# A change to a kernel

A Trainium2 kernel in Tile. Each change is traced through the code before it is run; then its result is given, and at the end why.

## The inputs

From the reference program:

~~~python
D_MODEL = 1024
BATCH = 1
SEQ = 1024
DEPTH = 2
MIX_WIDTH = D_MODEL
A_WIDTH = MIX_WIDTH // 2
B_WIDTH = MIX_WIDTH - A_WIDTH
A_HEADS = 4
A_V_HEAD = A_WIDTH // A_HEADS
A_QK_HEAD = A_V_HEAD // 2
B_HEAD = 64
B_Q_HEADS = B_WIDTH // B_HEAD
B_KV_HEADS = 2
B_REP = B_Q_HEADS // B_KV_HEADS
GRID_W = 64
ROPE_THETA = 10000.0
NUM_BUCKETS = 32
MAX_DISTANCE = 128
Q_BLOCK = 128
EPS = 1e-6
SPLIT_SIZES = [A_WIDTH, A_WIDTH, A_WIDTH, A_WIDTH,
               B_WIDTH, B_KV_HEADS * B_HEAD, B_KV_HEADS * B_HEAD, B_WIDTH]
IN_COLS = sum(SPLIT_SIZES)
SPLIT_POINTS = [int(v) for v in np.cumsum(SPLIT_SIZES)[:-1]]
D_MIX = D_MODEL
A_WIDTH_2 = D_MIX // 2
A_GROUPS = 8
A_GDIM = A_WIDTH_2 // A_GROUPS
CHUNK = 128
B_HEADS = 8
HEAD_DIM = (D_MIX - A_WIDTH_2) // B_HEADS
B_WIDTH_2 = B_HEADS * HEAD_DIM
IDX_HEADS = 8
IDX_DIM = HEAD_DIM
TOPK_MAX = 256
LN_EPS = 1e-5
ALPHA = (2.0 * DEPTH) ** 0.25
BETA = (8.0 * DEPTH) ** -0.25
D_IN = sum(SPLITS)
_drawn_inputs = setup_inputs
def setup_inputs(seed=0):
    out = dict(first_inputs(seed))
    for name, value in second_inputs(seed + 1).items():
        if name != "x":
            out[name + "_2"] = value
    return out
def setup_inputs(seed=0):
    import zlib
    import numpy as np
    out = dict(_drawn_inputs(seed))
    spreads = {}
    factors = {'q_norm_g': 8.0,
     'k_norm_g': 8.0,
     'v_norm_g_2': 31.692,
     'v_norm_b_2': 29.407,
     'b_spatial_2': 8.0}
    for name, (base, spread) in spreads.items():
        noise = np.random.default_rng([zlib.crc32(name.encode()), seed]).standard_normal(out[name].shape)
        drawn = base * np.exp(spread * noise) if base else spread * noise
        out[name] = __import__('jax').numpy.asarray(drawn.astype(out[name].dtype))
    for name, factor in factors.items():
        out[name] = (out[name] * factor).astype(out[name].dtype)
    return out
~~~

## The kernel

This version passes the check below. Parts that the changes do not touch are left out, as marked.

~~~python
import math
from collections import deque
from contextlib import ExitStack
import numpy as np
import concourse.bass as bass
import concourse.tile as tile
from concourse import mybir
from concourse._compat import with_exitstack
F32 = mybir.dt.float32
F32R = mybir.dt.float32r
I32 = mybir.dt.int32
AF = mybir.ActivationFunctionType
ALU = mybir.AluOpType
AX = mybir.AxisListType
PSUM = bass.MemoryType.PSUM
DRAM = bass.MemoryType.DRAM
D = 1024
S = 1024
KT = 8
# ... lines 20 to 27 stand in the diff
NEG = -1.0e30
BIG = 3.0e38
N_COLS = 3328
GW = 1920
GP = 2112
MM = 216
# ... lines 34 to 37 left out
def run_all(gen):
    for _ in gen:
        pass
def merge(primary, primary_cost, filler, filler_cost):
    done_p = done_f = 0.0
    ratio = filler_cost / max(primary_cost, 1.0)
    alive = filler is not None
    for c in primary:
        done_p += c
        while alive and done_f < done_p * ratio:
            try:
                done_f += next(filler)
            except StopIteration:
                alive = False
    if alive:
        run_all(filler)
class Kern:
    def __init__(self, ctx, tc, a, out):
# ... lines 56 to 61 stand in the diff
        self.ps_s = P(name="ps_s", bufs=2, space=PSUM)
        self.ps_b = P(name="ps_b", bufs=4, space=PSUM)
        self.dram = P(name="dram", bufs=1, space=DRAM)
# ... lines 65 to 75 stand in the diff
        return self.ps_s.tile([128, 1024], F32, tag="w", name=name)
    def rstd(self, v, n):
        nc = self.nc
        V = nc.vector
        y = self.st(n, name="rs_y")
        t = self.st(n, name="rs_t")
        vh = self.st(n, name="rs_v")
        V.tensor_scalar(y.bitcast(I32), v.bitcast(I32), -0.5, 1597463007.0, op0=ALU.mult, op1=ALU.add)
        V.tensor_scalar(vh, v, -0.5, None, op0=ALU.mult)
        for _ in range(3):
            V.tensor_tensor(t, y, y, op=ALU.mult)
            V.tensor_tensor(t, t, vh, op=ALU.mult)
            V.scalar_tensor_tensor(y, t, 1.5, y, op0=ALU.add, op1=ALU.mult)
        return y
    def split_pool(self, hi, lo, src):
        self.nc.gpsimd.tensor_scalar(hi, src, 1.0, 1.0, op0=ALU.mult, op1=ALU.mult)
        self.nc.gpsimd.tensor_tensor(lo, src, hi.bitcast(F32), op=ALU.subtract)
    def constants(self):
        nc, a = self.nc, self.a
        self.ident = self.consts.tile([128, 128], F32, name="ident")
# ... lines 96 to 100 left out
    def constants_late(self):
        nc, a = self.nc, self.a
        self.cos_a = self.block.tile([128, NT, 32], F32, name="cos_a")
        self.sin_a = self.block.tile([128, NT, 32], F32, name="sin_a")
# ... lines 105 to 120 left out
        nc.vector.tensor_reduce(sm, pr, axis=AX.X, op=ALU.add)
# ... lines 122 to 124 left out
        self.subg = []
# ... lines 126 to 152 left out
    def weights(self, wsrc, chunks):
        nc = self.nc
        raws, parts = {}, {}
        def load(i):
            c0, n = chunks[i]
            raws[i] = self.slot([128, KT, n], name="w_raw")
            nc.sync.dma_start(raws[i], wsrc[:, c0:c0 + n].rearrange("(k p) c -> p k c", p=128))
        def split(i):
            c0, n = chunks[i]
            hi = self.slot([128, KT, n], F32R, name="w_hi")
            lo = self.slot([128, KT, n], F32R, name="w_lo")
# ... lines 164 to 177 left out
    def project(self, wget, i, n, consume):
        nc = self.nc
        hi, lo = wget(i)
        for half in range(2):
            sl = slice(half * 512, half * 512 + 512)
            ps = self.bank(name="proj")
            for kt in range(KT):
                nc.tensor.matmul(ps[0:n], hi[:, kt, :], self.h_hi[kt][:, sl], start=kt == 0, stop=False)
                nc.tensor.matmul(ps[0:n], hi[:, kt, :], self.h_lo[kt][:, sl], start=False, stop=False)
                nc.tensor.matmul(ps[0:n], lo[:, kt, :], self.h_hi[kt][:, sl], start=False, stop=kt == KT - 1)
                if kt % 2 == 1:
                    if kt == KT - 1:
                        consume(half, ps)
                    yield 6 * MM
                    self.run_post()
    def later(self, steps, fn):
        self.post.append([steps, fn])
# ... lines 195 to 203 left out
    def put_q(self, qs, sl, ps, scale):
        nc = self.nc
        for c, (h, o) in enumerate(((slice(0, 64), slice(64, 128)), (slice(64, 128), slice(0, 64)))):
            nc.scalar.activation(qs[c][h, sl], ps[h], AF.Copy, scale=scale)
            nc.vector.scalar_tensor_tensor(qs[c][o, sl], ps[h], scale, qs[c].bitcast(F32)[h, sl],
                                           op0=ALU.mult, op1=ALU.subtract)
    def put_k(self, kd, kl, sl, ps):
        nc = self.nc
        for c, (h, o) in enumerate(((slice(0, 64), slice(64, 128)), (slice(64, 128), slice(0, 64)))):
            nc.scalar.activation(kd[c][h, sl], ps[h], AF.Copy)
            nc.scalar.activation(kd[c][o, sl], ps[h], AF.Copy)
            if isinstance(kl, list):
                nc.vector.tensor_tensor(kl[c][h, sl], ps[h], kd[c].bitcast(F32)[h, sl], op=ALU.subtract)
                nc.vector.tensor_tensor(kl[c][o, sl], ps[h], kd[c].bitcast(F32)[h, sl], op=ALU.subtract)
            else:
                nc.vector.tensor_tensor(kl[h, sl], ps[h], kd[c].bitcast(F32)[h, sl], op=ALU.subtract)
    def to_tokens(self, src, put):
        nc = self.nc
        for j in range(2):
            b = self.bank(name="tok").rearrange("p (t f) -> p t f", t=4)
            for i in range(4):
                t = 4 * j + i
                nc.tensor.transpose(b[:, i, :], src[:, t * 128:(t + 1) * 128], self.ident)
            put(j, b)
    def keep_raw(self, name):
        nc = self.nc
        raw = self.slot([128, S], name=name)
        def consume(half, ps):
            nc.scalar.copy(raw[:, half * 512:half * 512 + 512], ps)
        return raw, consume
    def gate_chunk(self, gate, scale=None):
        nc = self.nc
        def consume(half, ps):
            sl = slice(half * 512, half * 512 + 512)
            th = self.md([128, 512], name="th", tag="th")
            nc.scalar.activation(th, ps, AF.Tanh, scale=0.5)
            nc.vector.scalar_tensor_tensor(gate[:, sl], th, 1.0, ps, op0=ALU.add, op1=ALU.mult)
            if scale is not None:
                nc.gpsimd.tensor_scalar(gate[:, sl], gate[:, sl], scale, 1.0, op0=ALU.mult, op1=ALU.mult)
        return consume
# ... lines 244 to 247 left out
    def h_first(self, xt, t, g):
        nc = self.nc
        h = self.slot([128, D], name="nr_h")
        ss = self.st(1)
        nc.scalar.activation(h, xt, AF.Square, accum_out=ss)
        v = self.st(1)
        nc.vector.tensor_scalar(v, ss, 1.0 / D, EPS, op0=ALU.mult, op1=ALU.add)
        r = self.rstd(v, 1)
        nc.vector.tensor_scalar(h, xt, r, None, op0=ALU.mult)
        ts = slice(t * 128, t * 128 + 128)
        for j in range(2):
            b = self.bank(name="hT").rearrange("p (k f) -> p k f", k=4)
            for i in range(4):
                kt = 4 * j + i
                nc.tensor.transpose(b[:, i, :], h[:, kt * 128:kt * 128 + 128], self.ident)
            for i in range(4):
                kt = 4 * j + i
                gk = g[:, kt:kt + 1]
                nc.scalar.activation(self.h_hi[kt][:, ts], b[:, i, :], AF.Copy, scale=gk)
                nc.vector.scalar_tensor_tensor(self.h_lo[kt][:, ts], b[:, i, :], gk,
                                               self.h_hi[kt].bitcast(F32)[:, ts], op0=ALU.mult, op1=ALU.subtract)
# ... lines 269 to 330 stand in the diff
        yield from self.project(wget, i0, 128, consume)
        s.kd = [self.slot([128, S], F32R, name="g_kd") for _ in range(2)]
        s.kl = [self.slot([128, S], F32R, name="g_kl") for _ in range(2)]
        self.later(2, lambda: self.rope_rows(l, raw_k, self.kg[l], lambda sl, b: self.put_k(s.kd, s.kl, sl, b)))
        raw_v, consume = self.keep_raw("g_vT")
        yield from self.project(wget, i0 + 1, 128, consume)
        s.v = [self.slot([128, NT, 128], F32R, name="g_v") for _ in range(2)]
        def v_tok(j, b):
            js = slice(4 * j, 4 * j + 4)
            for g in range(2):
                hi, lo = s.v[g][:, js, 0:64], s.v[g][:, js, 64:128]
                nc.scalar.copy(hi, b[:, :, g * 64:g * 64 + 64])
                nc.vector.tensor_tensor(lo, b[:, :, g * 64:g * 64 + 64], hi.bitcast(F32), op=ALU.subtract)
        self.later(2, lambda: self.to_tokens(raw_v, v_tok))
    def proj_gqa(self, l, u, wget, i0):
        raw_q, consume = self.keep_raw("g_qT")
        yield from self.project(wget, i0, 128, consume)
        u.qs = [self.slot([128, S], F32R, name="g_q0"), self.slot([128, S], F32R, name="g_q1")]
        self.later(2, lambda: self.rope_rows(l, raw_q, self.qg[l], lambda sl, b: self.put_q(u.qs, sl, b, 0.125)))
        u.gate = self.slot([128, S], name="g_g")
        yield from self.project(wget, i0 + 1, 128, self.gate_chunk(u.gate))
        self.flush_post()
    def scores(self, ps, q, qrows, kd, kl, qb, n):
        nc = self.nc
        qc = slice(qb * 128, qb * 128 + 128)
        for c0 in range(0, n, 512):
            c = slice(c0, min(c0 + 512, n))
            nc.tensor.matmul(ps[:, c], q[:, qc], kd[:, c], start=True, stop=False)
            nc.tensor.matmul(ps[:, c], q[qrows, qc], kl[qrows, c], start=False, stop=True)
# ... lines 360 to 370 left out
    def attn_gqa(self, l, j, u, s, y_dram):
        nc = self.nc
        g = j // 2
        rows = (slice(0, 64), slice(64, 128))
        items = [(p, h, b) for p in range(4) for h in range(2) for b in range(2)]
        P, PT, Y = {}, {}, {}
        def stage_a(i):
# ... lines 378 to 380 left out
            nm, r = self.st(1), self.st(1)
            nc.vector.tensor_reduce(nm, ps, axis=AX.X, op=ALU.max, negate=True)
            pt = P[i] = self.slot([128, S], name="g_p")
            nc.scalar.activation(pt, ps, AF.Exp, bias=nm, accum_out=r)
            ri = self.st(1)
            nc.vector.reciprocal(ri, r)
            nc.gpsimd.tensor_scalar(pt, pt, ri, 0.5, op0=ALU.mult, op1=ALU.mult)
        def stage_b(i):
# ... lines 389 to 392 left out
            hi, lo = PT[p, h]
            self.flip(P.pop(i), 8, hi, lo, slice(b * 128, b * 128 + 128))
        def stage_c(i):
            p, h, b = items[i]
            hi, lo = PT.pop((p, h))
            po = self.bank(name="g_o")
# ... lines 399 to 408 left out
            if h == 1:
                ps = slice(p * 256, p * 256 + 256)
                nc.gpsimd.tensor_tensor(y, y, u.gate[:, ps], op=ALU.mult)
# ... lines 412 to 414 left out
        for i in range(n + 4):
            if i < n:
                stage_a(i)
                yield 4 * MM
            if 0 <= i - 2 < n:
                stage_b(i - 2)
                yield 8 * 107
            if 0 <= i - 3 < n and items[i - 3][2] == 1:
                stage_c(i - 3)
                yield 16 * 109
# ... lines 425 to 431 stand in the diff
        P, PT, C = {}, {}, {}
# ... lines 433 to 455 stand in the diff
            P[i] = pt[0]
        def stage_b(i):
            p, b = items[i]
# ... lines 459 to 461 left out
            hi, lo = PT[p]
            self.flip(P.pop(i), 8, hi, lo, slice(b * 128, b * 128 + 128))
        def stage_c(i):
            p, b = items[i]
# ... lines 466 to 475 stand in the diff
            nc.scalar.activation(sq, po, AF.Square)
            C[p] = (o, sq)
        def stage_d(i):
            p, b = items[i]
            o, sq = C[p]
            ps = self.bank(name="d_ss")
            for k in range(2):
                nc.tensor.matmul(ps[:, 2 * k:2 * k + 2], sq[:, 128 * k:128 * k + 128], self.ones2,
                                 start=True, stop=True)
            v = self.st(2)
            nc.vector.tensor_scalar(v, ps[:, 0:4].rearrange("p (k two) -> p k two", two=2)[:, :, 0],
                                    1.0 / 128, EPS, op0=ALU.mult, op1=ALU.add)
            r = self.rstd(v, 2)
            dh = self.md([128, 256], F32R, name="d_dh")
# ... lines 490 to 508 left out
        for i in range(n + 6):
            if i < n:
                stage_a(i)
                yield 8 * MM
            if 0 <= i - 2 < n:
                stage_b(i - 2)
                yield 8 * 107
            if 0 <= i - 3 < n and items[i - 3][1] == 1:
                stage_c(i - 3)
                yield 24 * 109
            if 0 <= i - 4 < n and items[i - 4][1] == 1:
                stage_d(i - 4)
                yield 400
            if 0 <= i - 5 < n and items[i - 5][1] == 1:
                stage_e(i - 5)
                yield 2 * 109
# ... lines 525 to 547 stand in the diff
        banks = []
        for c in range(2):
            cs = slice(c * 512, c * 512 + 512)
            b = self.bank(name="out")
            for kt in range(KT):
                nc.tensor.matmul(b, hi[:, kt, :], self.wo_hi[kt][:, cs], start=kt == 0, stop=False)
                nc.tensor.matmul(b, hi[:, kt, :], self.wo_lo[kt][:, cs], start=False, stop=False)
                nc.tensor.matmul(b, lo[:, kt, :], self.wo_hi[kt][:, cs], start=False, stop=kt == KT - 1)
            banks.append(b)
        return banks
    def out_first(self, l, y_dram, x_src, x_dst, next_h):
        nc, a = self.nc, self.a
        pg = self.slot([128, D], name="pg")
        nc.sync.dma_start(pg, bcast(a["post_norm_g"][l], D))
        ys = {t: self.load_y(y_dram, t) for t in range(2)}
        pend = None
        for t in range(NT):
# ... lines 565 to 570 left out
            ss = self.st(2)
# ... lines 572 to 574 left out
            nc.vector.tensor_tensor(v, ss[:, 0:1], ss[:, 1:2], op=ALU.add)
            nc.vector.tensor_scalar(v, v, 1.0 / D, EPS, op0=ALU.mult, op1=ALU.add)
            r = self.rstd(v, 1)
            for c in range(2):
                cs = slice(c * 512, c * 512 + 512)
# ... lines 580 to 584 left out
            pend = (t, xn)
        next_h(*pend)
    def first_layer(self, l, y_dram):
        a = self.a
# ... lines 589 to 595 stand in the diff
        wget = self.weights(w, chunks)
        self.post = []
        unit = [Ctx() for _ in range(8)]
        s = Ctx()
        PJ = 48 * MM
        def proj(k):
            if k < 4:
                return self.proj_diff(l, k, unit[k], wget, 4 * k), 4 * PJ
            def both():
                if k == 4:
# ... lines 606 to 611 stand in the diff
            return self.attn_gqa(l, k - 4, unit[k], s, y_dram), 16 * (4 * MM + 856) + 8 * 16 * 109
# ... lines 613 to 622 stand in the diff
        V = nc.vector
        self.cs_dram = [self.dram.tile([128, S], F32, name="cos2_d"), self.dram.tile([128, S], F32, name="sin2_d")]
        pi_ = self.slot([128, S], I32, name="pos_i")
        nc.sync.dma_start(pi_, bass.AP(tensor=a["positions_2"].tensor, offset=a["positions_2"].offset,
                                       ap=[[0, 128], [1, S]]))
        fs = self.block.tile([128, 2], F32, name="freq")
        nc.sync.dma_start(fs, a["freq"])
        ang = self.slot([128, S], name="ang")
        V.tensor_copy(ang, pi_)
        V.tensor_scalar(ang, ang, fs[:, 0:1], None, op0=ALU.mult)
        C1, C2 = 6.28125, 1.935307179586477e-3
        c2a = float(np.float32(np.round(C2 * 2.0 ** 22) / 2.0 ** 22))
        c2b = float(C2 - c2a)
        magic = 12582912.0
        for i, quarter in enumerate((0.25, 0.0)):
            n = self.slot([128, S], name="turns")
            V.tensor_scalar(n, ang, 1.0 / (2.0 * math.pi), quarter, op0=ALU.mult, op1=ALU.add)
            V.tensor_scalar(n, n, magic, None, op0=ALU.add)
            V.tensor_scalar(n, n, -magic, None, op0=ALU.add)
            r = self.slot([128, S], name="angr")
            V.scalar_tensor_tensor(r, n, -C1, ang, op0=ALU.mult, op1=ALU.add)
            V.scalar_tensor_tensor(r, n, -c2a, r, op0=ALU.mult, op1=ALU.add)
            V.scalar_tensor_tensor(r, n, -c2b, r, op0=ALU.mult, op1=ALU.add)
            if quarter:
                V.tensor_scalar(r, r, math.pi / 2, None, op0=ALU.add)
            else:
                V.tensor_scalar(r, r, fs[:, 1:2], None, op0=ALU.mult)
# ... lines 650 to 656 stand in the diff
        nc.sync.dma_start(c, a["c_2"][0].rearrange("(k p) -> p k", p=128))
        th = self.block.tile([128, KT], F32, name="c_th")
# ... lines 659 to 665 stand in the diff
                    w = self.slot([128, D], name="m_w")
                    nc.sync.dma_start(w, a["w_ada_2"][l, kt * 128:kt * 128 + 128, third * D:third * D + D])
                    if kt == 0:
# ... lines 669 to 675 stand in the diff
                row = self.slot([1, D], name="m_b")
# ... lines 677 to 683 stand in the diff
                    nc.tensor.matmul(b, self.ones_r, hi[:, cs], start=True, stop=False)
                    nc.tensor.matmul(b, self.ones_r, lo[:, cs], start=False, stop=True)
                    nc.vector.tensor_tensor(row[:, cs], row[:, cs], b[0:1], op=ALU.add)
                nc.sync.dma_start(self.mod_dram[l][third:third + 1, :], row)
    def constants_second(self):
        nc, a = self.nc, self.a
        self.cmask = self.block.tile([128, 256], F32, name="cmask")
# ... lines 691 to 693 left out
        self.zero_one = self.block.tile([128, 1], F32, name="zero_one")
# ... lines 695 to 706 left out
    def h_second(self, xt, t, scale, shift):
# ... lines 708 to 712 left out
        for j in range(2):
# ... lines 714 to 717 left out
            for i in range(4):
                kt = 4 * j + i
                x = self.md([128, 128], name="h2T", tag="h2T")
                nc.scalar.activation(x, b[:, i, :], AF.Identity, scale=scale[:, kt:kt + 1], bias=shift[:, kt:kt + 1])
                self.split_pool(self.h_hi[kt][:, ts], self.h_lo[kt][:, ts], x)
    def rope_cols(self, ps, sl, n, out):
        nc = self.nc
        sw = self.md([128, 512], name="sw", tag="th")
        for b in range(0, n, 64):
            nc.scalar.copy(sw[b:b + 32], ps[b + 32:b + 64])
            nc.scalar.copy(sw[b + 32:b + 64], ps[b:b + 32])
        nc.vector.tensor_tensor(out, ps[0:n], self.cos2[0:n, sl], op=ALU.mult)
        nc.gpsimd.tensor_tensor(sw[0:n], sw[0:n], self.sin2[0:n, sl], op=ALU.mult)
        nc.vector.tensor_tensor(out, out, sw[0:n], op=ALU.add)
# ... lines 732 to 738 stand in the diff
    def key_chunk(self, kd, kl, rest):
        nc = self.nc
# ... lines 741 to 747 stand in the diff
                nc.vector.tensor_tensor(kl[o, sl], r[0:64], kd.bitcast(F32)[0:64, sl], op=ALU.subtract)
        return consume
    def index_scores(self, qb, qi, ki, kil, wi):
        nc = self.nc
        n = 128 * (qb + 1)
        rows = (slice(0, 64), slice(64, 128))
        sc = self.slot([128, n], name="i_sc")
        for h in range(8):
            ps = self.wide("i_s")
            self.scores(ps, qi[h // 2][h % 2], rows[h % 2], ki, kil, qb, n)
            rl = self.slot([128, n], name="i_r")
            nc.scalar.activation(rl, ps[:, 0:n], AF.Relu)
            if h == 0:
                nc.vector.tensor_scalar(sc, rl, wi[:, qb, 0:1], None, op0=ALU.mult)
            else:
                nc.vector.scalar_tensor_tensor(sc, rl, wi[:, qb, h:h + 1], sc, op0=ALU.mult, op1=ALU.add)
        nc.vector.tensor_tensor(sc[:, n - 128:n], sc[:, n - 128:n], self.cmask[:, 128:256], op=ALU.add)
        return sc
    def top_masks(self, scs):
        nc = self.nc
        V = nc.vector
        qbs = sorted(scs)
        m = len(qbs)
        best = self.block.tile([128, 8], I32, name="tk_best")
        cand = self.block.tile([128, 8], I32, name="tk_cand")
        cnt = self.block.tile([128, 8], F32, name="tk_cnt")
        pred = self.block.tile([128, 8], I32, name="tk_pred")
        junk = self.slot([128, S], name="tk_junk")
        V.memset(best, -1)
        for bit in range(31, -1, -1):
            mask = -1 if bit == 31 else 1 << bit
            V.tensor_scalar(cand[:, 0:m], best[:, 0:m], mask, None, op0=ALU.bitwise_xor)
            for i, qb in enumerate(qbs):
                n = 128 * (qb + 1)
                V.tensor_scalar(junk[:, 0:n], scs[qb], cand.bitcast(F32)[:, i:i + 1], None, op0=ALU.is_ge,
                                op1=ALU.add, accum_out=cnt[:, i:i + 1])
                yield n / 0.96 + 130
            V.tensor_scalar(pred[:, 0:m], cnt[:, 0:m], TOPK - 0.5, None, op0=ALU.is_ge)
            V.copy_predicated(best[:, 0:m], pred[:, 0:m], cand[:, 0:m])
            yield 250
        for i, qb in enumerate(qbs):
            n = 128 * (qb + 1)
            sc, thr = scs[qb], best.bitcast(F32)[:, i:i + 1]
            need = self.st(1)
            V.tensor_scalar(junk[:, 0:n], sc, thr, None, op0=ALU.is_gt, op1=ALU.add, accum_out=need)
# ... lines 793 to 803 left out
    def sgu_weights(self, l):
        nc, a = self.nc, self.a
        raw = self.slot([128, 8, 128], name="ws_raw")
        nc.sync.dma_start(raw, a["w_spatial_2"][l].rearrange("g t s -> t g s"))
        nc.gpsimd.affine_select(raw, raw, pattern=[[0, 8], [-1, 128]], base=0, channel_multiplier=1,
                                compare_op=ALU.is_ge, fill=0.0)
        self.ws_hi = self.slot([128, 8, 128], F32R, name="ws_hi")
        self.ws_lo = self.slot([128, 8, 128], F32R, name="ws_lo")
        def put(j, b):
            js = slice(4 * j, 4 * j + 4)
            nc.scalar.copy(self.ws_hi[:, js, :], b)
            nc.vector.tensor_tensor(self.ws_lo[:, js, :], b, self.ws_hi.bitcast(F32)[:, js, :], op=ALU.subtract)
        self.to_tokens(raw.rearrange("p g s -> p (g s)"), put)
        self.bs = self.block.tile([128, 8], F32, name="b_s", tag="b_s")
        nc.sync.dma_start(self.bs, a["b_spatial_2"][l].rearrange("g t -> t g"))
    def sgu_rows(self, l, vt, stats):
        nc, a = self.nc, self.a
        mv = self.block.tile([128, NT, 2], F32, name="v_mv", tag="v_mv")
        for t in range(NT):
            nc.vector.bn_aggr(mv[:, t, :], stats[:, t].rearrange("p j s -> p (j s)"))
# ... lines 824 to 831 stand in the diff
        for j in range(4):
            x = vt[j]
            js = slice(j * 128, j * 128 + 128)
            for t in range(NT):
                nc.vector.tensor_scalar(x[:, t, :], x[:, t, :], mv[:, t, 0:1], r[:, t:t + 1],
                                        op0=ALU.subtract, op1=ALU.mult)
            nc.gpsimd.tensor_tensor(x, x, gb[:, None, js].to_broadcast([128, NT, 128]), op=ALU.mult)
            nc.gpsimd.tensor_tensor(x, x, bb[:, None, js].to_broadcast([128, NT, 128]), op=ALU.add)
            hi = self.slot([128, NT, 128], F32R, name="vn_hi")
            lo = self.slot([128, NT, 128], F32R, name="vn_lo")
            self.split_pool(hi, lo, x)
            mx = self.slot([128, NT, 128], name="mixed")
# ... lines 844 to 853 left out
    def proj_sgu(self, l, wget, i0, y_dram):
# ... lines 855 to 858 left out
        for j in range(4):
            raw, consume = self.keep_raw("vT")
# ... lines 861 to 869 left out
        for j in range(4):
            gate = self.slot([128, S], name="za")
# ... lines 872 to 886 left out
    def proj_keys(self, u, wget, i0):
        nc = self.nc
        u.kd = self.slot([128, S], F32R, name="s_kd")
        u.kl = self.slot([128, S], F32R, name="s_kl")
        raw = self.slot([64, S], name="s_vT")
# ... lines 892 to 903 left out
        u.qs = [self.slot([128, S], F32R, name="s_q0"), self.slot([128, S], F32R, name="s_q1")]
        yield from self.project(wget, i0, 128, self.q_chunk(u.qs))
        u.gate = self.slot([128, S], name="s_g")
        yield from self.project(wget, i0 + 1, 128, self.gate_chunk(u.gate))
        self.flush_post()
    def attn_sparse(self, hp, u, s, masks, y_dram):
        nc = self.nc
        rows = (slice(0, 64), slice(64, 128))
        items = [(p, h, b) for p in range(4) for h in range(2) for b in range(2)]
        P, PT, Y = {}, {}, {}
        def stage_a(i):
            p, h, b = items[i]
            qb = 2 * p + b
# ... lines 917 to 919 left out
            nm, r = self.st(1), self.st(1)
# ... lines 921 to 923 left out
            pt = P[i] = self.slot([128, n], name="s_p")
            nc.scalar.activation(pt, ps[:, 0:n], AF.Exp, bias=nm, scale=-1.0, accum_out=r)
            ri = self.st(1)
            nc.vector.reciprocal(ri, r)
            nc.gpsimd.tensor_scalar(pt, pt, ri, 0.5, op0=ALU.mult, op1=ALU.mult)
        def stage_b(i):
# ... lines 930 to 934 left out
            hi, lo = PT[p, h]
            self.flip(P.pop(i), 2 * p + b + 1, hi, lo, slice(b * 128, b * 128 + 128))
        def stage_c(i):
            p, h, b = items[i]
            hi, lo = PT.pop((p, h))
            po = self.bank(name="s_o")
# ... lines 941 to 968 left out
    def second_layer(self, l, y_dram):
        nc, a = self.nc, self.a
        chunks = [(3200, 72)] + [(2688 + 128 * j, 128) for j in range(4)]
# ... lines 972 to 977 left out
        wget = self.weights(a["w_in_2"][l], chunks)
# ... lines 979 to 982 left out
        ki = self.slot([128, S], F32R, name="i_kd")
        kil = self.slot([128, S], F32R, name="i_kl")
        wr = self.slot([8, S], name="i_wT")
        wi = self.block.tile([128, NT, 8], F32, name="i_w", tag="i_w")
        def rest(sl, ps):
            nc.scalar.copy(wr[:, sl], ps[64:72])
        run_all(self.project(wget, 0, 72, self.key_chunk(ki, kil, rest)))
        def w_tok():
            b = self.bank(name="i_wt")
            for t in range(NT):
                nc.tensor.transpose(b[:, 8 * t:8 * t + 8], wr[:, t * 128:t * 128 + 128], self.ident[0:8, 0:8])
            nc.vector.tensor_scalar(wi.rearrange("p t h -> p (t h)"), b[:, 0:64], 8.0 ** -0.5, None, op0=ALU.mult)
        self.later(2, w_tok)
        qi = []
        for j in range(4):
            qi.append([self.slot([128, S], F32R, name="i_q0"), self.slot([128, S], F32R, name="i_q1")])
            run_all(self.project(wget, 1 + j, 128, self.q_chunk(qi[j])))
        self.flush_post()
        scs = {qb: self.index_scores(qb, qi, ki, kil, wi) for qb in range(2, NT)}
        unit = [Ctx() for _ in range(4)]
        s = Ctx()
        def middle():
            yield from self.proj_sgu(l, wget, 5, y_dram)
            yield from self.proj_keys(s, wget, 17)
            yield from self.proj_pair(unit[0], wget, 18)
        merge(middle(), 15 * 48 * MM, self.top_masks(scs), 205000.0)
        for hp in range(4):
            g = self.attn_sparse(hp, unit[hp], s, scs, y_dram)
# ... lines 1011 to 1017 stand in the diff
        nc.sync.dma_start(gate, bcast(self.mod_dram[l][2], D))
        nc.sync.dma_start(lg, bcast(a["ln_g_2"][l], D))
        nc.sync.dma_start(lb, bcast(a["ln_b_2"][l], D))
        ys = {t: self.load_y(y_dram, t) for t in range(2)}
        pend = None
        for t in range(NT):
            xt = self.slot([128, D], name="xres2")
            nc.sync.dma_start(xt, x_src[t * 128:t * 128 + 128, :])
            banks = self.out_tile(ys.pop(t))
            if t + 2 < NT:
                ys[t + 2] = self.load_y(y_dram, t + 2)
            xn = self.slot([128, D], name="xn2")
            for c in range(2):
                cs = slice(c * 512, c * 512 + 512)
# ... lines 1032 to 1043 left out
def tile_two_blocks(ctx, tc, a, out, dbg=None):
# ... lines 1045 to 1048 left out
    with tc.tile_pool(name="block1", bufs=1) as k.block:
        g = k.col_gain(a["pre_norm_g"][0], "pre_g0")
        k.new_h()
        for t in range(NT):
            xt = k.slot([128, D], name="x_in")
# ... lines 1054 to 1064 stand in the diff
                g = k.col_gain(a["pre_norm_g"][l + 1], f"pre_g{l + 1}")
                nh = lambda t, xn, g=g: k.h_first(xn, t, g)
            else:
                sh, sc = k.col_gain(k.mod_dram[0][0], "shift0"), k.col_gain(k.mod_dram[0][1], "scale0")
                nh = lambda t, xn, sc=sc, sh=sh: k.h_second(xn, t, sc, sh)
            k.out_first(l, y_dram, x, x_new, nh)
            x = x_new
    with tc.tile_pool(name="block2", bufs=1) as k.block:
        k.constants_second()
        for l in range(DEPTH):
            y_dram = k.dram.tile([D, S], F32, name=f"y2_{l}")
            k.second_layer(l, y_dram)
            if l + 1 < DEPTH:
                x_new = k.dram.tile([S, D], F32, name=f"x2_{l}")
                k.new_h()
                sh, sc = k.col_gain(k.mod_dram[1][0], "shift1"), k.col_gain(k.mod_dram[1][1], "scale1")
# ... lines 1081 to 1086 left out
def shape_constants():
    c = {"ident": np.eye(128, dtype=np.float32)}
    rows = np.repeat(np.arange(16, dtype=np.float32), 64)
# ... lines 1090 to 1120 left out
~~~

## The check

Each version is built for the chip and then run in the instruction-level simulator with its race detector on. The run must end, and the outputs must be finite and agree with the reference within bounds. A version can fail by a data race, a semaphore race, a deadlock, NaN or inf, wrong values, a read of memory that it has not written, or a refusal by the build. The simulator fills memory that was never written with NaN and refuses most reads of bytes that still belong to an earlier tile. Tile gives a tile its slot at its first write; tiles of one tag take their slots in the order in which the code first writes them, while other ready work may be reordered; a deadlock over slots is found when the kernel is built. The race detector takes semaphore waits and drains, with what follows from them, as order. Queue order serves between TensorE's matmuls and transposes, except in the row-tile case below; on another engine it does not order a compute instruction's write after an earlier compute instruction's read, whatever the distance. It also counts as data races, when nothing orders them, two engines on one PSUM bank and 32-partition quadrant, reads included; two matmuls from different row tiles of one tiling mode into one bank and quadrant; and two Pool instructions in which different Q7 cores both read or both write the same 16 partitions, the cores being counted from each operand's start partition. A wait on an engine's compute instruction covers its earlier compute instructions. Most reads of SBUF or PSUM bytes last written under another tensor's name are refused, padding included.

## Change 1, to the kernel above

~~~diff
--- before.py
+++ after.py
@@ -20,8 +20,9 @@
 NT = 8
 DEPTH = 2
 EPS = 1e-6
-N_SLOTS = 43
-MID_BUFS = {"md": 8, "y": 3, "th": 3, "h2T": 4, "ro": 2, "vg": 1, "vb": 1}
+N_SLOTS = 39
+N_PAIRS = 3
+MID_BUFS = {"md": 7, "y": 3, "th": 4, "h2T": 2}
 LN_EPS = 1e-5
 ALPHA = (2.0 * DEPTH) ** 0.25
 TOPK = 256
@@ -56,6 +57,7 @@
         self.tc, self.nc, self.a, self.out = tc, tc.nc, a, out
         P = lambda **k: ctx.enter_context(tc.tile_pool(**k))
         self.slots = P(name="slots", bufs=N_SLOTS)
+        self.pairs = P(name="pairs", bufs=N_PAIRS)
         self.consts = P(name="consts", bufs=1)
         self.small = P(name="small", bufs=24)
         self.mid = P(name="mid", bufs=4)
@@ -65,11 +67,12 @@
         self.block = None
     def slot(self, shape, dt=F32, name="slot"):
         return self.slots.tile(shape, dt, tag="s", name=name)
+    def pair(self, shape, dt=F32, name="pair"):
+        return self.pairs.tile(shape, dt, tag="p", name=name)
     def st(self, n, dt=F32, name="st"):
         return self.small.tile([128, n], dt, tag="st", name=name, padded_shape=[128, 16])
     def md(self, shape, dt=F32, name="md", tag="md"):
-        pool = self.mid if tag in ("md", "y", "th", "h2T") else self.block
-        return pool.tile(shape, dt, tag=tag, name=name, bufs=MID_BUFS[tag])
+        return self.mid.tile(shape, dt, tag=tag, name=name, bufs=MID_BUFS[tag])
     def bank(self, shape=(128, 512), name="bank"):
         return self.ps_b.tile(list(shape), F32, tag="b", name=name)
     def wide(self, name="wide"):
@@ -269,62 +272,73 @@
     def new_h(self):
         self.h_hi = [self.slot([128, S], F32R, name="h_hi") for _ in range(KT)]
         self.h_lo = [self.slot([128, S], F32R, name="h_lo") for _ in range(KT)]
+    def with_side(self, gen, cost, side, n):
+        done = taken = 0
+        for c in gen:
+            yield c
+            done += c
+            while taken < n * done / cost:
+                taken += 1
+                next(side, None)
     def proj_diff(self, l, hd, u, wget, i0):
         nc = self.nc
-        u.qs = [self.slot([128, S], F32R, name="d_q0"), self.slot([128, S], F32R, name="d_q1")]
-        yield from self.project(wget, i0, 128, lambda half, ps: self.put_q(
-            u.qs, slice(half * 512, half * 512 + 512), ps, 0.125))
+        raw, consume = self.keep_raw("d_vT")
+        yield from self.project(wget, i0, 128, consume)
+        u.v = self.pair([128, NT, 256], F32R, name="d_v")
+        def v_tok(j, b):
+            v = u.v[:, 4 * j:4 * j + 4, :]
+            nc.scalar.copy(v[:, :, 0:128], b)
+            nc.vector.tensor_tensor(v[:, :, 128:256], b, v.bitcast(F32)[:, :, 0:128], op=ALU.subtract)
+        self.later(2, lambda: self.to_tokens(raw, v_tok))
+        u.gate = self.slot([128, S], name="d_g")
+        yield from self.project(wget, i0 + 1, 128, self.gate_chunk(u.gate, self.subg[l]))
         u.kd = [self.slot([128, S], F32R, name="d_k0"), self.slot([128, S], F32R, name="d_k1")]
         u.kl = self.slot([128, S], F32R, name="d_kl")
-        yield from self.project(wget, i0 + 1, 128, lambda half, ps: self.put_k(
+        yield from self.project(wget, i0 + 2, 128, lambda half, ps: self.put_k(
             u.kd, u.kl, slice(half * 512, half * 512 + 512), ps))
-        raw, consume = self.keep_raw("d_vT")
-        yield from self.project(wget, i0 + 2, 128, consume)
-        u.v = [self.slot([128, 4, 256], F32R, name="d_v0"), self.slot([128, 4, 256], F32R, name="d_v1")]
-        def v_tok(j, b):
-            nc.scalar.copy(u.v[j][:, :, 0:128], b)
-            nc.vector.tensor_tensor(u.v[j][:, :, 128:256], b, u.v[j].bitcast(F32)[:, :, 0:128], op=ALU.subtract)
-        self.later(2, lambda: self.to_tokens(raw, v_tok))
-        u.gate = self.slot([128, S], name="d_g")
-        yield from self.project(wget, i0 + 3, 128, self.gate_chunk(u.gate, self.subg[l]))
+        u.qs = [self.slot([128, S], F32R, name="d_q0"), self.slot([128, S], F32R, name="d_q1")]
+        yield from self.project(wget, i0 + 3, 128, lambda half, ps: self.put_q(
+            u.qs, slice(half * 512, half * 512 + 512), ps, 0.125))
         self.flush_post()
     def rope_rows(self, l, raw, g, done):
         nc = self.nc
         qt = self.slot([128, NT, 128], name="r_q")
         sq = self.slot([128, NT, 128], name="r_sq")
+        ta = self.slot([128, NT, 2, 32], name="r_ta")
+        q4 = qt.rearrange("p t (h d) -> p (t h) d", d=64)
+        qp = qt.rearrange("p t (h i two) -> p t h i two", h=2, two=2)
+        op = sq.rearrange("p t (h i two) -> p t h i two", h=2, two=2)
         def take(j, b):
             nc.scalar.copy(qt[:, 4 * j:4 * j + 4, :], b)
             nc.scalar.activation(sq[:, 4 * j:4 * j + 4, :], b, AF.Square)
-        self.to_tokens(raw, take)
-        q4 = qt.rearrange("p t (h d) -> p (t h) d", d=64)
-        ss = self.st(16)
-        nc.vector.tensor_reduce(ss, sq.rearrange("p t (h d) -> p (t h) d", d=64), axis=AX.X, op=ALU.add)
-        v = self.st(16)
-        nc.vector.tensor_scalar(v, ss, 1.0 / 64, EPS, op0=ALU.mult, op1=ALU.add)
-        r = self.rstd(v, 16)
-        nc.vector.tensor_tensor(q4, q4, r[:, :, None].to_broadcast([128, 16, 64]), op=ALU.mult)
-        nc.gpsimd.tensor_tensor(q4, q4, g[:, None, :].to_broadcast([128, 16, 64]), op=ALU.mult)
-        o = sq
-        qp = qt.rearrange("p t (h i two) -> p t h i two", h=2, two=2)
-        op = o.rearrange("p t (h i two) -> p t h i two", h=2, two=2)
-        ta = self.slot([128, NT, 2, 32], name="r_ta")
-        for h in range(2):
-            x0, x1 = qp[:, :, h, :, 0], qp[:, :, h, :, 1]
-            o0, o1 = op[:, :, h, :, 0], op[:, :, h, :, 1]
-            th = ta[:, :, h, :]
-            nc.vector.tensor_tensor(o0, x0, self.cos_a, op=ALU.mult)
-            nc.gpsimd.tensor_tensor(th, x1, self.sin_a, op=ALU.mult)
-            nc.vector.tensor_tensor(o0, o0, th, op=ALU.subtract)
-            nc.vector.tensor_tensor(o1, x0, self.sin_a, op=ALU.mult)
-            nc.gpsimd.tensor_tensor(th, x1, self.cos_a, op=ALU.mult)
-            nc.vector.tensor_tensor(o1, o1, th, op=ALU.add)
+        def norm():
+            ss = self.st(16)
+            nc.vector.tensor_reduce(ss, sq.rearrange("p t (h d) -> p (t h) d", d=64), axis=AX.X, op=ALU.add)
+            v = self.st(16)
+            nc.vector.tensor_scalar(v, ss, 1.0 / 64, EPS, op0=ALU.mult, op1=ALU.add)
+            r = self.rstd(v, 16)
+            nc.vector.tensor_tensor(q4, q4, r[:, :, None].to_broadcast([128, 16, 64]), op=ALU.mult)
+            nc.gpsimd.tensor_tensor(q4, q4, g[:, None, :].to_broadcast([128, 16, 64]), op=ALU.mult)
+        def turn(h, i):
+            t = (self.cos_a, self.sin_a)
+            th = ta[:, :, i, :]
+            nc.vector.tensor_tensor(op[:, :, h, :, i], qp[:, :, h, :, 0], t[i], op=ALU.mult)
+            nc.gpsimd.tensor_tensor(th, qp[:, :, h, :, 1], t[1 - i], op=ALU.mult)
+        def close(h, i):
+            nc.vector.tensor_tensor(op[:, :, h, :, i], op[:, :, h, :, i], ta[:, :, i, :],
+                                    op=ALU.add if i else ALU.subtract)
         def back():
             for j in range(2):
                 b = self.bank(name="rope")
                 for i in range(4):
-                    nc.tensor.transpose(b[:, i * 128:(i + 1) * 128], o[:, 4 * j + i, :], self.ident)
+                    nc.tensor.transpose(b[:, i * 128:(i + 1) * 128], sq[:, 4 * j + i, :], self.ident)
                 done(slice(j * 512, j * 512 + 512), b)
-        self.later(8, back)
+        self.to_tokens(raw, take)
+        self.later(2, norm)
+        for h in range(2):
+            self.later(4 + 2 * h, lambda h=h: (turn(h, 0), turn(h, 1)))
+            self.later(6 + 2 * h, lambda h=h: (close(h, 0), close(h, 1)))
+        self.later(10, back)
     def proj_kv(self, l, s, wget, i0):
         nc = self.nc
         raw_k, consume = self.keep_raw("g_kT")
@@ -425,7 +439,7 @@
     def attn_diff(self, l, hd, u, y_dram):
         nc = self.nc
         rows = (slice(0, 64), slice(64, 128))
-        G = self.block.tile([128, GW], F32, name="Gb", tag="Gb")
+        G = self.pair([128, GW], name="Gb")
         g = self.g_dram[hd]
         nc.sync.dma_start(G, bass.AP(tensor=g.tensor, offset=g.offset + 127, ap=[[GP - 1, 128], [1, GW]]))
         items = [(p, b) for p in range(4) for b in range(2)]
@@ -433,23 +447,20 @@
         def stage_a(i):
             p, b = items[i]
             qb = 2 * p + b
-            pt, r = [], []
-            S2 = []
+            ps, nm, r, pt = [], [], [], []
             for c in range(2):
-                ps = self.wide("d_s")
-                self.scores(ps, u.qs[c], rows[c], u.kd[c], u.kl, qb, S)
-                S2.append(ps)
+                ps.append(self.wide("d_s"))
+                self.scores(ps[c], u.qs[c], rows[c], u.kd[c], u.kl, qb, S)
             for c in range(2):
-                ps = S2[c]
-                nm, rr = self.st(1), self.st(1)
-                nc.vector.tensor_tensor_reduce(ps, ps, G[:, 896 - 128 * qb:1920 - 128 * qb], -1.0, BIG,
-                                               op0=ALU.add, op1=ALU.min, accum_out=nm)
-                e = self.slot([128, S], name="d_p")
-                nc.scalar.activation(e, ps, AF.Exp, bias=nm, scale=-1.0, accum_out=rr)
-                ri = self.st(1)
-                nc.vector.reciprocal(ri, rr)
-                pt.append(e)
-                r.append(ri)
+                nm.append(self.st(1))
+                nc.vector.tensor_tensor_reduce(ps[c], ps[c], G[:, 896 - 128 * qb:1920 - 128 * qb], -1.0, BIG,
+                                               op0=ALU.add, op1=ALU.min, accum_out=nm[c])
+            for c in range(2):
+                pt.append(self.slot([128, S], name="d_p"))
+                r.append(self.st(1))
+                nc.scalar.activation(pt[c], ps[c], AF.Exp, bias=nm[c], scale=-1.0, accum_out=r[c])
+            for c in range(2):
+                nc.vector.reciprocal(r[c], r[c])
             nc.gpsimd.tensor_scalar(pt[0], pt[0], r[0], 1.0, op0=ALU.mult, op1=ALU.mult)
             nc.gpsimd.tensor_scalar(pt[1], pt[1], r[1], self.neg_lam[l], op0=ALU.mult, op1=ALU.mult)
             nc.gpsimd.tensor_tensor(pt[0], pt[0], pt[1], op=ALU.add)
@@ -466,10 +477,10 @@
             hi, lo = PT.pop(p)
             po = self.bank(name="d_o")[:, 0:256]
             for kt in range(8):
-                v, j, k = u.v[kt // 4], kt // 4, kt % 4
-                nc.tensor.matmul(po, v[:, k, 0:128], hi[j][:, k, :], start=kt == 0, stop=False)
-                nc.tensor.matmul(po, v[:, k, 0:128], lo[j][:, k, :], start=False, stop=False)
-                nc.tensor.matmul(po, v[:, k, 128:256], hi[j][:, k, :], start=False, stop=kt == 7)
+                v, j, k = u.v[:, kt, :], kt // 4, kt % 4
+                nc.tensor.matmul(po, v[:, 0:128], hi[j][:, k, :], start=kt == 0, stop=False)
+                nc.tensor.matmul(po, v[:, 0:128], lo[j][:, k, :], start=False, stop=False)
+                nc.tensor.matmul(po, v[:, 128:256], hi[j][:, k, :], start=False, stop=kt == 7)
             o = self.md([128, 256], name="d_os")
             sq = self.md([128, 256], name="d_sq")
             nc.scalar.copy(o, po)
@@ -525,23 +536,28 @@
     def load_w_out(self, w):
         nc = self.nc
         self.wo_hi, self.wo_lo = [], []
+        raws = []
+        def load(kt):
+            raws.append(self.slot([128, D], name="wo_raw"))
+            nc.sync.dma_start(raws[kt], w[kt * 128:kt * 128 + 128, :])
+        load(0)
         for kt in range(KT):
-            raw = self.slot([128, D], name="wo_raw")
-            nc.sync.dma_start(raw, w[kt * 128:kt * 128 + 128, :])
+            if kt + 1 < KT:
+                load(kt + 1)
             hi = self.slot([128, D], F32R, name="wo_hi")
             lo = self.slot([128, D], F32R, name="wo_lo")
-            self.split_pool(hi, lo, raw)
+            self.split_pool(hi, lo, raws[kt])
             self.wo_hi.append(hi)
             self.wo_lo.append(lo)
-            yield 0
+            yield 1.0
     def load_y(self, y_dram, t):
         nc = self.nc
         raw = self.slot([128, KT, 128], name="y_raw")
         nc.sync.dma_start(raw, y_dram[:, t * 128:t * 128 + 128].rearrange("(k p) t -> p k t", p=128))
-        hi = self.slot([128, KT, 128], F32R, name="y_hi")
-        lo = self.slot([128, KT, 128], F32R, name="y_lo")
-        self.split_pool(hi, lo, raw)
-        return hi, lo
+        y = self.pair([128, 2, KT, 128], F32R, name="y_hl")
+        nc.scalar.copy(y[:, 0], raw)
+        nc.gpsimd.tensor_tensor(y[:, 1], raw, y.bitcast(F32)[:, 0], op=ALU.subtract)
+        return y[:, 0], y[:, 1]
     def out_tile(self, yt):
         nc = self.nc
         hi, lo = yt
@@ -589,7 +605,7 @@
         w = a["w_in"][l]
         chunks = []
         for hd in range(4):
-            chunks += [(hd * 128, 128), (512 + hd * 128, 128), (1024 + hd * 128, 128), (1536 + hd * 128, 128)]
+            chunks += [(1024 + hd * 128, 128), (1536 + hd * 128, 128), (512 + hd * 128, 128), (hd * 128, 128)]
         chunks += [(2560, 128), (2688, 128)]
         for j in range(4):
             chunks += [(2048 + j * 128, 128), (2816 + j * 128, 128)]
@@ -606,6 +622,7 @@
                     yield from self.proj_kv(l, s, wget, 16)
                 yield from self.proj_gqa(l, unit[k], wget, 18 + 2 * (k - 4))
             return both(), (4 if k == 4 else 2) * PJ
+        ada = self.modulation(l)
         def attn(k):
             if k < 4:
                 return self.attn_diff(l, k, unit[k], y_dram), 8 * (8 * MM + 856) + 4 * (2616 + 618)
@@ -613,10 +630,12 @@
         run_all(proj(0)[0])
         for k in range(8):
             g, c = attn(k)
+            if 4 <= k < 7:
+                g = self.with_side(g, c, ada, 27.0 / 3)
             if k < 7:
                 merge(g, c, *proj(k + 1))
             else:
-                merge(g, c, self.load_w_out(a["w_out"][l]), 1.0)
+                merge(g, c, self.load_w_out(a["w_out"][l]), 8.0)
             unit[k] = None
     def tables_second(self):
         nc, a = self.nc, self.a
@@ -650,7 +669,7 @@
             V.tensor_scalar(r, r, 3.1415925, -3.1415925, op0=ALU.min, op1=ALU.max)
             nc.scalar.activation(r, r, AF.Sin)
             nc.sync.dma_start(self.cs_dram[i], r)
-    def modulation(self):
+    def modulation_start(self):
         nc, a = self.nc, self.a
         self.mod_dram = [self.dram.tile([3, D], F32, name=f"mod{l}") for l in range(DEPTH)]
         c = self.block.tile([128, KT], F32, name="c_raw")
@@ -659,7 +678,10 @@
         nc.scalar.activation(th, c, AF.Tanh, scale=0.5)
         nc.vector.scalar_tensor_tensor(th, th, 1.0, c, op0=ALU.add, op1=ALU.mult)
         nc.vector.tensor_scalar(th, th, 0.5, None, op0=ALU.mult)
-        for l in range(DEPTH):
+        self.cond = th
+    def modulation(self, l):
+        nc, a, th = self.nc, self.a, self.cond
+        if True:
             for third in range(3):
                 acc = self.slot([128, D], name="m_acc")
                 for kt in range(KT):
@@ -669,7 +691,7 @@
                         nc.vector.tensor_scalar(acc, w, th[:, 0:1], None, op0=ALU.mult)
                     else:
                         nc.vector.scalar_tensor_tensor(acc, w, th[:, kt:kt + 1], acc, op0=ALU.mult, op1=ALU.add)
-                    yield 1200
+                    yield 1.0
                 hi = self.slot([128, D], F32R, name="m_hi")
                 lo = self.slot([128, D], F32R, name="m_lo")
                 self.split_pool(hi, lo, acc)
@@ -677,7 +699,7 @@
                 nc.sync.dma_start(row, a["b_ada_2"][l:l + 1, third * D:third * D + D])
                 if third == 1:
                     nc.vector.tensor_scalar(row, row, 1.0, None, op0=ALU.add)
-                yield 1200
+                yield 1.0
                 for i in range(2):
                     cs = slice(i * 512, i * 512 + 512)
                     b = self.bank(name="mod")
@@ -732,7 +754,7 @@
     def q_chunk(self, qs):
         def consume(half, ps):
             sl = slice(half * 512, half * 512 + 512)
-            r = self.md([128, 512], name="ro", tag="ro")
+            r = self.md([128, 512], name="ro", tag="th")
             self.rope_cols(ps, sl, 128, r)
             self.put_q(qs, sl, r, 0.125)
         return consume
@@ -741,7 +763,7 @@
         def consume(half, ps):
             sl = slice(half * 512, half * 512 + 512)
             rest(sl, ps)
-            r = self.md([128, 512], name="ro", tag="ro")
+            r = self.md([128, 512], name="ro", tag="th")
             self.rope_cols(ps, sl, 64, r[0:64])
             for o in (slice(0, 64), slice(64, 128)):
                 nc.scalar.copy(kd[o, sl], r[0:64])
@@ -824,8 +846,8 @@
         v = self.st(8)
         nc.vector.tensor_scalar(v, mv[:, :, 1], LN_EPS, None, op0=ALU.add)
         r = self.rstd(v, 8)
-        gb = self.md([128, 512], name="v_g", tag="vg")
-        bb = self.md([128, 512], name="v_b", tag="vb")
+        gb = self.slot([128, 512], name="v_g")
+        bb = self.slot([128, 512], name="v_b")
         nc.sync.dma_start(gb, bcast(a["v_norm_g_2"][l], 512))
         nc.sync.dma_start(bb, bcast(a["v_norm_b_2"][l], 512))
         self.mixed = []
@@ -1011,7 +1033,7 @@
             if hp < 3:
                 merge(g, 25000.0, self.proj_pair(unit[hp + 1], wget, 20 + 2 * hp), 2 * 48 * MM)
             else:
-                merge(g, 25000.0, self.load_w_out(a["w_out_2"][l]), 1.0)
+                merge(g, 25000.0, self.load_w_out(a["w_out_2"][l]), 8.0)
     def out_second(self, l, y_dram, x_src, x_dst, next_h):
         nc, a = self.nc, self.a
         gate, lg, lb = (self.slot([128, D], name=n) for n in ("o_gate", "o_g", "o_b"))
@@ -1054,11 +1076,12 @@
             nc.sync.dma_start(xt, x[t * 128:t * 128 + 128, :])
             k.h_first(xt, t, g)
         k.constants_late()
-        k.tables_second()
-        run_all(k.modulation())
+        k.modulation_start()
         for l in range(DEPTH):
             y_dram = k.dram.tile([D, S], F32, name=f"y{l}")
             k.first_layer(l, y_dram)
+            if l == 0:
+                k.tables_second()
             x_new = k.dram.tile([S, D], F32, name=f"x{l}")
             k.new_h()
             if l + 1 < DEPTH:
~~~

### Trace

1. Hunks in order.
- Constants: `N_SLOTS` 43→39, `N_PAIRS = 3`, `md` 8→7, `th` 3→4, `h2T` 4→2; `ro`, `vg`, `vb` dropped.
- New pool `pairs` (tag `p`) and `pair()`; `md()` always uses `mid`.
- `with_side`: steps a side generator beside a primary.
- `proj_diff`: order v, gate, k, q; `u.v` one pair tile `[128,8,256]`.
- `rope_rows`: split into deferred `norm`, `turn`, `close`, `back`; `ta` indexed by `i`.
- `attn_diff`: `G` into `pairs`; stage_a regrouped, reciprocal in place; stage_c indexes `u.v[:, kt, :]`.
- `load_w_out`: prefetch, cost 1.0. `load_y`: pair tile `[128,2,8,128]`, hi on ScalarE.
- `first_layer`: chunk order; `ada` stepped beside units 4..6; filler cost 8.0.
- `modulation` split into start and per layer; `ro` into `th`; `gb`, `bb` into slots; `tables_second` after `first_layer(0)`.

2. Columns. The new chunks are v 1024, gate 1536, k 512, q 0 (plus hd·128). They match `i0` to `i0+3` of `proj_diff`. For hd=3 these are 1408, 1920, 896, 384.

3. `u.v`. `v_tok(j)` writes tokens tiles 4j..4j+3, hi in 0:128 and lo in 128:256. kt=5 formerly read `u.v[1][:,1]` and now reads `u.v[:,5]`, the same block. `flush_post` ends `proj_diff`, so both halves are written before attention.

4. Is `modulation(l)` fully drained? Per third there are 8 yields in the kt loop and one after `row`, 9 in all and 27 in total. The matmuls and `dma_start(self.mod_dram[l][third:third + 1, :], row)` come after the ninth yield. `next` call n runs up to yield n. The tail of third 0 runs in call 10 and that of third 1 in call 19. The tail of third 2 needs call 28.

5. Calls given per unit. `n = 27.0/3 = 9.0`, and the loop is `while taken < n * done / cost`. The cost is 16·(864+856)+8·16·109 = 27520+13952 = 41472. The yields of `attn_gqa` are 16·864 + 16·856 + 8·1744 = 13824+13696+13952 = 41472, equal to the cost. At the end 9·41472/41472 = 9.0 exactly, so `taken` stops at 9. `merge` runs `for c in primary` to exhaustion, so the code after the last `yield c` does run. Midway, at done = 20736, the bound is 4.5 and taken is 5.

6. Totals. k = 4, 5, 6 give 27 calls. `taken` restarts per unit, and k=7 has no side. No `run_all(ada)` follows the loop in the diff; the line after `unit[k] = None` is `def tables_second`. Call 27 stops at the yield after the `row` load of third 2. The two matmuls, the add and the store into `mod_dram[l][2:3]` are never traced, for l=0 and for l=1. Row 2 has no writer.

7. Who reads row 2? `out_second` has `nc.sync.dma_start(gate, bcast(self.mod_dram[l][2], D))`, first at l=0 of block2. That is a DMA read of 4 KiB of a DRAM tile that nothing wrote, while rows 0 and 1 were written. The simulator fills such memory with NaN, and the check names a read of unwritten memory as a failure. The use of `gate` is left out; by its name it multiplies the output. The abandoned `hi`, `lo` and `row` tiles have writers only, so they release after their writes and hold no slot.

8. Rows 0 and 1. `col_gain(k.mod_dram[0][0])` and `[0][1]` are read after `first_layer(1)`, and they were written in calls 10 and 19 of layer 0. `mod_dram[1][0..1]` are read in block2, after layer 1. `self.cond` is a block1 tile, used only inside `first_layer`. `cs_dram` is written after layer 0; its load in `second_layer` is left out but comes later. These reads all have writers.

9. Pair slots in `attn_diff`. `merge` starts the primary first, so first writes go v0, G0, v1, G1, v2, and so on. During attn(k), v_k, G_k and v_{k+1} are live, 3 of 3. G1 is the fourth tile and waits for v0 or G0. Their last readers are all in attn(0), traced before G1's DMA, so the wait ends. v2 likewise waits only on attn(0) readers. G at 1920·4 = 7680 B fits the 8192 B slot.

10. Pair slots in the out loops. y0 and y1 are preloaded. At t=0 `out_tile(y0)` is traced, then y2 takes the third slot. At t=1, y3 needs y0, whose matmuls are already traced. The last load, y7 at t=5, needs y4. `out_second` shows this order; the matching lines of `out_first` are left out, and even the reverse order holds only three. A ScalarE copy into F32R, then a Pool subtract on SBUF operands, is legal, and Tile orders them.

11. Space. Slots fall by 16 KiB, pairs add 24 KiB, `md` −1 KiB, `th` +2 KiB, `h2T` −1 KiB: +8 KiB permanent. Block1 loses `Gb` (7680 B), net +512 B. Block2 loses `ro`, `vg`, `vb` (8 KiB), net 0. The total cannot be formed from the printed lines.

12. 39 slots. `u.v` (2), y hi/lo (2 per tile) and G left the pool. `gb`, `bb`, the modulation tiles (acc, w, hi, lo, row) and one more `wo_raw` entered. In the out loops: wo 16, new h 16, pg 1, plus xt, xn, pending xn, y_raw and h, about 38. In `out_second`, gate/lg/lb make 35 plus xt, xn, pending xn and y_raw, 39. In `second_layer`: h 16, qi 8, ki/kil/wr 3, scs up to 6, rl, plus weight chunks. This is tight, and the left-out lines keep the peak from being settled. A slot deadlock at build is possible but not shown.

13. `th` with 4. `q_chunk` holds `r` and `sw` per half. `sw` is written first, then `r`, and two halves use 4. The next half waits only on earlier readers. `h2T` with 2: each `x` is released after its Pool split. The `md` peak at 7 depends on left-out lines of stage_d and stage_e.

14. `rope_rows` timing. Delays are norm 2, turn(0) 4, close(0) 6, turn(1) 6, close(1) 8, back 10. At delay 6, close(0) was appended before turn(1). In list order it reads `ta[:,:,i]` before turn(1) overwrites it. `run_post` is left out. The arithmetic holds: i=0 gives x0·cos − x1·sin, i=1 gives x0·sin + x1·cos. `norm` reads `sq` before `turn` overwrites it. For q, the call comes 2 steps late and the gate projection gives 8 steps; the rest falls to `flush_post`, which is also left out.

15. stage_a. Two `wide` tiles fit `ps_s` bufs=2 as before. `reciprocal(r[c], r[c])` is an exact in-place `[128,1]` operation, and Tile orders it after the activation's accumulator write. `mod` banks live briefly within one side step, against 4 buffers.

16. Weighing. The missing 28th step is certain on every schedule: `mod_dram[l][2]` is never written and is read by DMA in `out_second`. A slot deadlock from steps 12–13 would come first, at build, but rests on unseen lines. The read of unwritten DRAM precedes any NaN it would spread through the gate. The forecast is a failure at that read, with NaN in the output as the second reading.

Verdict before the run: it reads memory that it has not written, or goes out of bounds (chance of passing: 2 in 100).

### Result

The version deadlocked.

~~~text
DeadlockException: Deadlock detected!
Tile s_s_19887 (needed by I-19888, InstMatmult from kernel.py::372) is waiting for a slot of tag 'w' of pool 'ps_s' (bufs=2); all of that tag's slots are held by s_s_19817, s_s_19842.
Tile s_o_19870 (needed by I-19871, InstMatmult from kernel.py::967) is waiting for a slot of tag 'b' of pool 'ps_b' (bufs=4); all of that tag's slots are held by pT_19784, pT_19837, pT_19859, pT_19866.
Tile s_pl_19776 (needed by I-19787, InstTensorTensor from kernel.py::383) is waiting for a slot of tag 's' of pool 'slots' (bufs=39); all of that tag's slots are held by cos2_17021, h_hi_15811, h_hi_15812, h_hi_15813, h_hi_15814, h_hi_15815, h_hi_15816, h_hi_15817, h_hi_15818, h_lo_15819, h_lo_15820, h_lo_15821, h_lo_15822, h_lo_15823, h_lo_15824, h_lo_15825, h_lo_15826, i_sc_17463, i_sc_17513, i_sc_17563, i_sc_17629, i_sc_17695, i_sc_17761, s_g_19352, s_g_19640, s_kd_19100, s_kl_19101, s_ph_19773, s_ph_19774, s_pl_19775, s_q0_19216, s_q0_19441, s_q1_19217, s_q1_19442, s_v_19215, sin2_17022, w [cut]
If the tiles on a line above must be live at the same time, raise bufs= for their tag or give some of them another tag.
  line 1140, in kernel: with tile.TileContext(nc) as tc:
~~~

## Trying a fix

Pool `slots` is the root: all 39 are held while `s_pl_19776` waits. Before the list is cut at "w" it names 36: 16 h, 6 `i_sc`, `cos2`, `sin2`, `s_kd`, `s_kl`, `s_v`, 2 `s_g`, 4 q tiles, 2 `s_ph`, `s_pl_19775`. Likely the transposes in the four `pT` banks wait for that slot, and so the softmax of both `s_s` tiles. `N_SLOTS` 43→39 took four slots, but the tiles moved to `pairs` are not used by `attn_sparse`. Four slots are owed here, while all three pairs stand idle until `load_y`. Each unit's two q tiles fill one 8 KiB pair; two live units return four slots without more SBUF. Separately, steps 4 to 7 hold: `modulation` needs its 28th call, so `ada` is drained after unit 6.

~~~diff
--- before.py
+++ after.py
@@ -638,4 +638,6 @@
                 merge(g, c, self.load_w_out(a["w_out"][l]), 8.0)
             unit[k] = None
+            if k == 6:
+                run_all(ada)
     def tables_second(self):
         nc, a = self.nc, self.a
@@ -924,5 +926,6 @@
         self.later(2, tok)
     def proj_pair(self, u, wget, i0):
-        u.qs = [self.slot([128, S], F32R, name="s_q0"), self.slot([128, S], F32R, name="s_q1")]
+        q = self.pair([128, 2, S], F32R, name="s_q")
+        u.qs = [q[:, 0], q[:, 1]]
         yield from self.project(wget, i0, 128, self.q_chunk(u.qs))
         u.gate = self.slot([128, S], name="s_g")
~~~

With both units' q tiles outside, 39 slots match the old 43 less four in this phase. Pairs hold two live units of three; a later q or `y_hl` waits only on readers traced earlier. The drain writes row 2 of `mod_dram` in both layers and leaves the first 27 calls in place. Left-out lines could still raise the slot peak in `attn_sparse` or hide a race, so the pass is likely but not certain. Chance of passing: 72 in 100.

The patched version passed the check.

The build no longer deadlocks, and the patched version passed; it was not run on a chip. It cures the fault for the check: the sparse q tiles leave the short tag. Each unit's two q tiles now free together, and the last step of `ada`, which change 1 never traced, is now traced after unit 6. Passing `28.0 / 3` to `with_side` would also reach call 28, but that was not run. The transposes in the `pT` banks did not wait for the slot, since a bank is held only from its first write: the message names an `InstTensorTensor` as waiting for `s_pl_19776`, which fits the subtract that empties a `pT` bank. Neither hunk was run alone, so the drain rests on the recount of steps 4 to 7.

## Why change 1 failed

The rule comes from the check's description and the message: a tile takes a slot of its tag at its first write, and when all of that tag's slots are held, that write waits until an earlier tile of the tag is released. Before the change, the four extra slots protected the same tiles in this phase. In the failing version the other tags were, by inference, blocked behind that wait. The patch that passed adds no bank, so more banks were not what the repair had to supply.

On a chip. The build stops while the instructions are being ordered, so no program exists and nothing reaches a chip.

The trace in hindsight. Step 12 counted `second_layer` only at the index phase ("scs up to 6, rl"), left out `cos2` and `sin2`, which the message shows in the pool, and closed with "possible but not shown". No step counted `attn_sparse` merged with `proj_pair`; savings from other phases were left to offset the cut.

Step 12's "G left the pool" is false: `G` came from `self.block`. The modulation tiles did not enter the pool either: they came from `self.slot` before the change, which only moved them in time into `first_layer`. Step 7's "writers only" is false of `hi`, which the subtract in `split_pool` reads.

Steps 4 to 6 count the calls rightly: 27 made, 28 needed. Step 6's "two matmuls, the add" is one pass of `for i in range(2)`; the untraced tail holds four matmuls and two adds. The patched version makes the last one through `run_all(ada)`; the forecast read of unwritten `mod_dram[l][2]` was never reached by a run. Step 16 ranked it above the build-time risk it had itself named as earlier.

To carry over. When a change lowers `bufs` of a tag shared by the whole kernel, count the live tiles in each phase, above all where two generators are merged and the change moved nothing out of the tag. Settle that count before ranking a run-time fault first, since a slot deadlock stops the build.
